# A change to a kernel

A Trainium2 kernel in raw Bass. Each change is traced through the code before it is run; then its result is given, and at the end why.

## The inputs

From the reference program:

~~~python
D_MODEL = 1024
BATCH = 1
SEQ = 512
DEPTH = 1
CHUNK = 64
D_RNN = 1024
RNN_BLOCKS = 16
RNN_BLOCK_DIM = D_RNN // RNN_BLOCKS
CONV_WIDTH = 4
LRU_C = 8.0
N_HEADS = 16
N_KV_HEADS = 4
HEAD_DIM = 64
D_ATTN = N_HEADS * HEAD_DIM
D_KV = N_KV_HEADS * HEAD_DIM
IDX_HEADS = 8
IDX_DIM = 64
TOPK_MAX = 256
D_FF = 4 * D_MODEL
N_BRANCHES = 2
EPS = 1e-6
SPLITS = (D_RNN, D_RNN, D_ATTN, D_KV, D_KV, IDX_HEADS * IDX_DIM, IDX_DIM, IDX_HEADS, N_BRANCHES * D_MODEL)
D_IN = D_RNN + D_RNN + D_ATTN + D_KV + D_KV + IDX_HEADS * IDX_DIM + IDX_DIM + IDX_HEADS + N_BRANCHES * D_MODEL
MEM_LEN = 256
GLA_HEADS = 4
GLA_DK = 64
GLA_DV = 128
GLA_RANK = 16
GLA_TAU = 16.0
GLA_CHUNK = 64
SWA_HEADS = 8
SWA_KV_HEADS = 2
SWA_DH = 64
WINDOW = 128
REL_BUCKETS = 32
REL_MAX_DIST = 128
CROSS_HEADS = 4
CROSS_DH = D_MODEL // CROSS_HEADS
D_FF_2 = 2816
CONV_WIDTH_2 = 3
GLA_KW = GLA_HEADS * GLA_DK
GLA_VW = GLA_HEADS * GLA_DV
SWA_QW = SWA_HEADS * SWA_DH
SWA_KVW = SWA_KV_HEADS * SWA_DH
def setup_inputs(seed=0):
    out = dict(first_inputs(seed))
    for name, value in second_inputs(seed + 1).items():
        if name != "x":
            out[name + "_2"] = value
    return out
def setup_inputs(seed=0):
    import zlib
    import numpy as np
    out = dict(_drawn_inputs(seed))
    spreads = {}
    factors = {'norm1_w': 3.591,
     'rg_ba': 8.0,
     'rg_bx': 8.0,
     'q_norm_w': 8.0,
     'k_norm_w': 8.0,
     'idx_k_norm_w': 6.307,
     'gate_b': 8.0,
     'norm2_w': 2.814,
     'norm_mix_2': 4.761,
     'b_alpha_2': 3.636,
     'gla_gain_2': 8.0,
     'sinks_2': 45.048,
     'norm_cross_2': 8.0,
     'norm_mem_2': 8.0,
     'norm_ffn_2': 15.76,
     'conv_b_2': 32.405,
     'norm_final_2': 8.076}
    for name, (base, spread) in spreads.items():
        noise = np.random.default_rng([zlib.crc32(name.encode()), seed]).standard_normal(out[name].shape)
        drawn = base * np.exp(spread * noise) if base else spread * noise
        out[name] = __import__('jax').numpy.asarray(drawn.astype(out[name].dtype))
    for name, factor in factors.items():
        out[name] = (out[name] * factor).astype(out[name].dtype)
    return out
~~~

## The kernel

This version passes the check below. Parts that the changes do not touch are left out, as marked.

~~~python
from contextlib import ExitStack
import numpy as np
import concourse.bass as bass
from concourse import mybir
F32 = mybir.dt.float32
F32R = mybir.dt.float32r
BF16 = mybir.dt.bfloat16
I32 = mybir.dt.int32
ALU = mybir.AluOpType
ACT = mybir.ActivationFunctionType
AX = mybir.AxisListType.X
ds = bass.ds
P = 128
T = 512
D = 1024
KT = D // P
QT = T // P
MEM = 256
EPS = 1e-6
SLOTS = 4
J_IK = 0
J_IQ = 1
J_K = 5
J_V = 7
J_Q = 9
J_RNN = 17
J_MIX = 33
J_G1 = 49
J_OA = 57
J_OUT = 65
J_FF = 73
J_IN2 = 137
J_OUT2 = 156
J_QC = 164
J_MEM = 172
J_OC = 188
J_FF2 = 196
FF2_GROUPS = (8, 8, 6)
J_END = J_FF2 + 2 * sum(FF2_GROUPS) + 8 * len(FF2_GROUPS)
assert J_END % SLOTS == 0
VEC = {}
NVEC = 0
# ... lines 43 to 48 left out
UNSEEN = -2.0e38
TAKEN = -3.0e38
TOP_K = 128
SEL_ROWS = 32
Y_ATT = 9
MASKED = -1.0e30
GELU_A = 0.7978845608028654
GELU_B = 0.044715
class Steps:
    def __init__(self, eng, sem):
        self.eng, self.sem, self.n, self.more = eng, sem, 0, 0
    def did(self, ins):
        ins.then_inc(self.sem, 1)
        self.n += 1
    def wait(self):
        self.eng.wait_ge(self.sem, self.more + self.n)
    def enter(self, i, per):
        self.more = self.more + i * per
        return self.n
    def leave(self, began, count, per, more):
        assert self.n - began == per, (self.n - began, per)
        self.n, self.more = began + per * count, more
def heads_of_tile(t):
    return (t, 4 + t) if t < 4 else (4 + t, 8 + t)
def build(nc, w_all, x_t, mem_t, vecs, consts, sel_c, rg_w, consts2, row_table, out):
    with ExitStack() as ctx:
        def sb(name, shape, dt=F32):
            return ctx.enter_context(nc.sbuf_tensor(name, shape, dt))
        def sem(name):
            return ctx.enter_context(nc.semaphore(name))
# ... lines 79 to 98 left out
        sq = sb("sq", [P, 2, T])
        acc = sb("acc", [P, T])
        row = acc
        rstd = sb("rstd", [P, T])
        arena = sb("arena", [P, 38, T])
        x = arena[:, 30:38, :]
        def tiles(i, n=1):
            return arena[:, i:i + n, :]
        def flat(ap):
            return ap.rearrange("p a b -> p (a b)")
        p1 = tiles(0, 17)
        score = tiles(17, 3)
        kz = tiles(20, 4)
        vz = tiles(24, 4).rearrange("p g (t c) -> p g t c", c=P)
        keep = flat(tiles(28, 2)).bitcast(BF16).rearrange("p (t c) -> p t c", c=T)
        ikz = tiles(30, 2)
        rel = tiles(32, 2)
        q_raw = tiles(9, 8)
        y_att = tiles(Y_ATT, 8)
        prob = tiles(30, 4)
        prob_t = tiles(34, 4)
        q_now = tiles(17, 2)
        mix = tiles(0, 8)
        gate = arena[:, 19, :]
        sg1 = tiles(20, 8)
        act_t = tiles(0, 2)
        act_s = tiles(2, 2)
        PAD = 8
        rx = [flat(tiles(32, 2))[:, 0:PAD + T], flat(tiles(34, 2))[:, 0:PAD + T]]
        rg = [arena[:, 0, :], arena[:, 1, :]]
        rc = [arena[:, 2, :], arena[:, 3, :]]
# ... lines 130 to 134 left out
        in2 = tiles(0, 19)
        in2_tile = [12] + list(range(12)) + list(range(13, 19))
        c2 = flat(tiles(27, 2))
        w_alpha = c2[:, 0:256]
        rel_rows = c2[:, 256:384]
        bucket = c2[:, 384:768]
        g_qd = tiles(19, 4)
        g_ki = tiles(23, 2)
        g_ke = tiles(25, 2).rearrange("p a b -> p (a b)").rearrange("p (t c) -> p t c", c=256)
        g_bc = tiles(27, 2)
        g_e = arena[:, 29, :]
        g_vt = [arena[:, i, :].rearrange("p (t c) -> p t c", c=P) for i in (27, 28, 29, 0)]
        g_st = flat(tiles(4, 4)).rearrange("p (a n c) -> p a n c", a=2, c=P)
        g_at = [arena[:, i, :] for i in (1, 2, 3, 12)]
        g_o = tiles(23, 4)
        s_kz = tiles(2, 2)
        s_vz = tiles(17, 2).rearrange("p g (t c) -> p g t c", c=P)
        s_bias = flat(tiles(4, 4)).rearrange("p (h c) -> p h c", c=256)
        s_toep = flat(tiles(19, 4)).rearrange("p (h c) -> p h c", c=256)
        s_p = [flat(tiles(i, 2)).rearrange("p (n c) -> p n c", c=256) for i in (19, 21)]
        s_pt = [flat(tiles(i, 2)).rearrange("p (n c) -> p n c", c=P) for i in (27, 0)]
        s_y = tiles(13, 4)
        row_sb = arena[:, 29, :]
        c_q = tiles(0, 8)
        c_k = flat(tiles(8, 4)).rearrange("p (k c) -> p k c", c=MEM)
        c_v = flat(tiles(12, 4)).rearrange("p (e c) -> p e c", c=D)
        c_p = [flat(tiles(i, 2)).rearrange("p (n c) -> p n c", c=MEM) for i in (22, 24)]
        c_pt = [tiles(20, 2), tiles(26, 2)]
        c_vt = flat(tiles(16, 4)).rearrange("p (k c) -> p k c", c=MEM)
        memx = flat(tiles(20, 4)).rearrange("p (k c) -> p k c", c=MEM)
        rstd_m = arena[:, 28, 0:MEM]
# ... lines 166 to 170 left out
        job_ps = [ctx.enter_context(nc.psum_tensor(f"job{i}", [P, T], F32)) for i in range(2)]
        s_ps = [ctx.enter_context(nc.psum_tensor(f"score{i}", [P, T], F32)) for i in range(3)]
        t_ps = [ctx.enter_context(nc.psum_tensor(f"turn{i}", [P, T], F32)) for i in range(2)]
        o_ps = ctx.enter_context(nc.psum_tensor("o", [P, T], F32))
# ... lines 175 to 178 left out
        SEMS = {}
        def s(name):
            if name not in SEMS:
                SEMS[name] = sem(name)
            return SEMS[name]
        def vcol(name, i=0, n=1):
            if isinstance(i, int):
                return vec[:, VEC[name] + i:VEC[name] + i + n]
            return vec[:, ds(i + VEC[name], n)]
        def at(t, i):
            return t[:, i, :] if isinstance(i, int) else flat(t[:, ds(i, 1), :])
        block = ctx.enter_context(nc.Block())
        @block.sync
        def _(sp):
            for sl in range(SLOTS):
                if sl >= 1:
                    sp.wait_ge(x_landed[sl], 16)
                sp.dma_start(raw[:, sl], w_all[sl]).then_inc(raw_landed[sl], 16)
            with sp.Fori(1, J_END // SLOTS) as i:
                for sl in range(SLOTS):
                    sp.wait_ge(s("lo_ready"), i * SLOTS + (sl + 1 - SLOTS))
                    sp.dma_start(raw[:, sl], w_all[ds(i * SLOTS + sl, 1)].rearrange("a p c -> p (a c)")).then_inc(
                        raw_landed[sl], 16)
        @block.gpsimd
        def _(pool):
            nc.gpsimd.memset(rbuf[:], 0.0).then_inc(s("zeroed"), 1)
            with pool.Fori(0, J_END // SLOTS) as i:
                for sl in range(SLOTS):
                    pool.wait_ge(s("hi_ready"), i * SLOTS + (sl + 1))
                    nc.gpsimd.tensor_tensor(w_lo[:, sl], raw[:, sl], w_hi[:, sl].bitcast(F32),
                                            ALU.subtract).then_inc(s("lo_ready"), 1)
# ... lines 210 to 220 left out
        def stat_cols(c):
            return {2: rbuf[:, :, 0:20], 5: rbuf[:, :, 0:8], 7: rbuf[:, 0:2, 0:2]}.get(c, rbuf[:, :, 0:2])
        @block.tensor
        def _(pe):
            mm, tp = nc.tensor.matmul, nc.tensor.transpose
            def block_of(k, kts, hi, lo, n=T, last=7):
                sl, ps = k % SLOTS, job_ps[k % 2]
                for kt in kts:
                    c = slice(kt * P, kt * P + P)
                    mm(ps[:, 0:n], w_hi[:, sl, c], hi[:, kt, 0:n], start=kt == 0, stop=False)
                    mm(ps[:, 0:n], w_hi[:, sl, c], lo[:, kt, 0:n], start=False, stop=False)
                    ins = mm(ps[:, 0:n], w_lo[:, sl, c], hi[:, kt, 0:n], start=False, stop=kt == last)
                return ins
            def open_job(k, m=0):
                pe.wait_ge(s("lo_ready"), 4 * m + (k + 1))
                if not (isinstance(m, int) and k + 4 * m < 2):
                    pe.wait_ge(s("job_taken"), 4 * m + (k - 1))
            def job(k, hi, lo, m=0, n=T, last=7, tiles_ready=None):
                open_job(k, m)
                if tiles_ready is None:
                    block_of(k, range(last + 1), hi, lo, n, last).then_inc(s("job_done"), 1)
                    return
                counts, base = tiles_ready
                for kt in range(last + 1):
                    pe.wait_ge(counts, base + kt + 1)
                    ins = block_of(k, [kt], hi, lo, n, last)
                ins.then_inc(s("job_done"), 1)
            def sum_stat(src, col, rhs):
                for t in range(QT):
                    ins = mm(sums[:, t, col:col + 2], src[:, t * P:t * P + P], rhs, start=True, stop=True)
                return ins
            def turn_stat(c):
                pe.wait_ge(s("st_inv"), c + 1)
                for t in range(QT):
                    ins = tp(s_ps[2][:, t * P:t * P + P], rbuf[:, t, :], ident)
                ins.then_inc(s("st_turn"), 1)
            def spread(t, ps):
                return mm(ps, sel[:, t, :], row[0:SEL_ROWS, :], start=True, stop=True)
            def norm_stat(c, n):
                pe.wait_ge(s("acc_done"), 8 * n + 8)
                sum_stat(acc, 0, ones2).then_inc(s("st_sum"), 1)
            def norm_spread(c, k=None, hi=None, lo=None, n=T):
                if k is not None:
                    open_job(k)
                    block_of(k, range(0, 4), hi, lo, n)
                turn_stat(c)
                if k is not None:
                    block_of(k, range(4, 6), hi, lo, n)
                pe.wait_ge(s("st_row"), c + 1)
                spread(0, t_ps[0][:]).then_inc(s("norm_spread"), 1)
                if k is not None:
                    block_of(k, range(6, 8), hi, lo, n).then_inc(s("job_done"), 1)
# ... lines 273 to 281 left out
            for t in range(QT):
                ins = tp(t_ps[1][:, t * P:t * P + P], p1[:, 0, t * P:t * P + P], ident)
            ins.then_inc(s("iw_turned"), 1)
            pe.wait_ge(s("st_row"), 2)
            pe.wait_ge(s("rstd_ready"), 1)
            spread(0, t_ps[0][:]).then_inc(s("qk_spread"), 1)
            job(J_IQ + 3, a_hi, a_lo)
            job(J_K, a_hi, a_lo)
            job(J_K + 1, a_hi, a_lo)
            pe.wait_ge(s("ik_landed"), 16)
            pe.wait_ge(s("job_taken"), 5)
            for n in range(24):
                t, h = 1 + n // 8, n % 8
                if n >= 3:
                    pe.wait_ge(s("idx_relu"), n - 2)
                mm(s_ps[n % 3][:, 0:P * (t + 1)], p1[:, J_IQ + h // 2, t * P:t * P + P],
                   ikz[:, h % 2, 0:P * (t + 1)], start=True, stop=True).then_inc(s("idx_mm"), 1)
            job(J_V, a_hi, a_lo)
            job(J_V + 1, a_hi, a_lo)
            pe.wait_ge(s("qk_sq"), 2)
            sum_stat(sq[:, 1], 0, halves).then_inc(s("qk_sum"), 1)
            with pe.Fori(0, 2) as i:
                for k in range(4):
                    job(J_Q + k, a_hi, a_lo, m=i)
                    pe.wait_ge(s("qk_sq"), 4 * i + (k + 3))
                    for t in range(QT):
                        ins = mm(o_ps[:, ds(i * 8 + (t * 32 + 2 * k + 2), 2)], sq[:, k % 2, t * P:t * P + P],
                                 halves, start=True, stop=True)
                    ins.then_inc(s("qk_sum"), 1)
            turn_v = [t_ps[0], t_ps[1]]
            pe.wait_ge(s("iw_ready"), 1)
            for c in range(2):
# ... lines 314 to 323 left out
            for n in range(10):
                if n >= 4:
                    pe.wait_ge(s("qk_normed"), n - 3)
                spread(n, (t_ps + s_ps)[n % 4][:]).then_inc(s("qk_spread"), 1)
            def rnn_gates(u, i):
                pe.wait_ge(s("conv_done"), i * 2 + (u + 1))
                pe.wait_ge(s("rgw_landed"), (i + 1) * 16)
                for c in range(2):
                    ins = mm(rnn_ps[u][c][:], rgw[:, u, c * P:c * P + P], rc[u], start=True, stop=True)
                ins.then_inc(s("rnn_mm"), 1)
            def rnn_body(i, ahead):
                job(J_RNN + 2, a_hi, a_lo, m=i)
                job(J_RNN + 3, a_hi, a_lo, m=i)
                rnn_gates(0, i)
                if ahead:
                    job(J_RNN + 4, a_hi, a_lo, m=i)
                    rnn_gates(1, i)
                    job(J_RNN + 5, a_hi, a_lo, m=i)
# ... lines 342 to 345 left out
            def head(kvt, i, hh):
# ... lines 347 to 350 left out
                def scores(qt, ps):
                    w = P * (qt + 1)
                    mm(ps[:, 0:w], identb[:], keep[:, qt, 0:w], start=True, stop=False)
                    mm(ps[:, 0:w], q_now[:, u, qt * P:qt * P + P], kz[:, 2 * kvt + half, 0:w],
                       start=False, stop=True).then_inc(s("att_mm"), 1)
                if half == 0:
                    pe.wait_ge(s("q_copied"), i * 2 + (kvt * 4 + u + 1))
# ... lines 358 to 399 left out
            def jobs8(k, hi, lo, m=0, tiles_ready=None, n=T, last=7):
                with pe.Fori(0, 2) as i:
                    for c in range(4):
                        job(k + c, hi, lo, m=i + m, n=n, last=last, tiles_ready=tiles_ready if c == 0 else None)
# ... lines 404 to 420 left out
            def in2_jobs(first, n):
                for k in range(J_IN2 + first, J_IN2 + first + n):
                    job(k, b_hi, b_lo)
# ... lines 424 to 427 left out
            pe.wait_ge(s("c2_landed"), 16)
            pe.wait_ge(s("job_taken"), J_IN2 + 1)
            mm(s_ps[2][:, 0:384], rel_rows, bucket, start=True, stop=True).then_inc(s("rel_mm"), 1)
            for c in range(2):
                ins = mm(s_ps[c][:], w_alpha[:, c * P:c * P + P], in2[:, 12, :], start=True, stop=True)
            ins.then_inc(s("gla_z"), 1)
            in2_jobs(3, 7)
            pe.wait_ge(s("job_taken"), J_IN2 + 9)
            for h in range(4):
                if h == 2:
# ... lines 438 to 450 left out
            def gla_products(h):
                for t in range(QT):
                    c = slice(t * P, t * P + P)
                    ins = mm((s_ps + s_ps)[h][:, c], g_ki[:, h // 2, c], g_qd[:, h, c], start=True, stop=True)
                ins.then_inc(s("gla_att"), 1)
# ... lines 456 to 489 left out
            for h in range(4):
# ... lines 491 to 493 left out
                ins = sum_stat(sq[:, h % 2], 2 * h, ones2)
                ins.then_inc(s("st_sum") if h == 3 else s("go_sum"), 1)
            pe.wait_ge(s("job_taken"), J_OUT2)
            for t in range(QT):
                ins = tp(t_ps[0][:, t * P:t * P + P], in2[:, 18, t * P:t * P + P], ident)
            ins.then_inc(s("sv_turned"), 1)
            def bias_band(c):
                mm(t_ps[(c + 1) % 2][:], flip, s_toep[:, 2 * c:2 * c + 2, :], start=True, stop=True).then_inc(
                    s("bias_mm"), 1)
            def go_spread(h):
                spread(h, job_ps[h % 2][:]).then_inc(s("go_spread"), 1)
            pe.wait_ge(s("toep_landed"), 16)
            bias_band(0)
            turn_stat(5)
            pe.wait_ge(s("swa_values"), 1)
            bias_band(1)
            for c in (2, 3):
                pe.wait_ge(s("bias_ready"), c - 1)
                bias_band(c)
            banks = ((s_ps[0], s_ps[1]), (s_ps[2], o_ps))
            def swa_scores(n):
                t, half = n // 2, n % 2
                if n >= 2:
                    pe.wait_ge(s("swa_s"), n - 1)
                for b in range(QT):
                    k0 = max(b - 1, 0) * P
                    c0 = b % 2 * 256 + (P if b == 0 else 0)
                    ins = mm(banks[n % 2][b // 2][:, c0:b % 2 * 256 + 256], in2[:, 13 + t, b * P:b * P + P],
                             s_kz[:, half, k0:(b + 1) * P], start=True, stop=True)
                ins.then_inc(s("swa_mm"), 1)
            pe.wait_ge(s("swa_keys"), 1)
            swa_scores(0)
            pe.wait_ge(s("st_row"), 6)
            go_spread(0)
            go_spread(1)
            swa_scores(1)
            for h in (2, 3):
                pe.wait_ge(s("go_normed"), h - 1)
                go_spread(h)
            for n in range(8):
                t, half = n // 2, n % 2
                pe.wait_ge(s("swa_prob"), n + 1)
                if n >= 1:
                    pe.wait_ge(s("swa_pt"), 2 * n)
                for c in range(2):
                    for b in (2 * c, 2 * c + 1):
                        for e in range(2):
                            if b == 0 and e == 0:
                                continue
                            ins = tp(t_ps[c][:, (b % 2 * 2 + e) * P:(b % 2 * 2 + e + 1) * P],
                                     s_p[n % 2][:, b, e * P:e * P + P], ident)
                    ins.then_inc(s("swa_turn"), 1)
                if n < 6:
                    swa_scores(n + 2)
                pe.wait_ge(s("swa_pt"), 2 * n + 2)
                if n == 0:
                    pe.wait_ge(s("go_normed"), 4)
                if half == 0 and t >= 2:
                    pe.wait_ge(s("swa_out"), t - 1)
                for b in range(QT):
                    for e in range(2):
                        if b == 0 and e == 0:
                            continue
                        ins = mm(job_ps[t % 2][:, b * P:b * P + P], s_vz[:, half, b - 1 + e, :],
                                 s_pt[n % 2][:, 2 * b + e, :], start=half == 0 and b == 0,
                                 stop=half == 1 and b == 3 and e == 1, skip_group_check=True)
                ins.then_inc(s("swa_pv"), 1)
            pe.wait_ge(s("swa_out"), 4)
            jobs8(J_OUT2, a_hi, a_lo, tiles_ready=(s("y2lo_ready"), 0))
# ... lines 563 to 579 left out
            def cross_scores(c):
                if c >= 2:
                    pe.wait_ge(s("cr_exp"), 4 * (c - 1))
                for q in range(QT):
                    for e in range(2):
                        ins = mm(banks[c % 2][q // 2][:, q % 2 * 256:q % 2 * 256 + 256],
                                 c_q[:, 2 * c + e, q * P:q * P + P], c_k[:, 2 * c + e, :],
                                 start=e == 0, stop=e == 1)
                ins.then_inc(s("cr_mm"), 1)
# ... lines 589 to 648 left out
        def _(act):
            fn = nc.scalar.activation
            def split(k, m=0):
                sl = k % SLOTS
                act.wait_ge(raw_landed[sl], 16 * m + 16 * (k // SLOTS + 1))
                if not (isinstance(m, int) and k + 4 * m < SLOTS):
                    act.wait_ge(s("job_done"), 4 * m + (k - 3))
                fn(w_hi[:, sl], raw[:, sl], ACT.Copy).then_inc(s("hi_ready"), 1)
            def root(c):
                act.wait_ge(s("st_ms"), c + 1)
                fn(stat_cols(c), stat_cols(c), ACT.Sqrt).then_inc(s("st_root"), 1)
            def rows(c):
                act.wait_ge(s("st_turn"), c + 1)
                fn(row[:], s_ps[2][:], ACT.Copy).then_inc(s("st_row"), 1)
            def take_rstd(n, dst=None, w=T):
                act.wait_ge(s("norm_spread"), n)
                fn(rstd[:] if dst is None else dst, t_ps[0][:, 0:w], ACT.Copy).then_inc(s("rstd_ready"), 1)
            def square_tile(n, f, src):
                if 8 * n + f >= 2:
                    act.wait_ge(s("acc_done"), max(8 * n + f - 1, 1))
                fn(sq[:, f % 2, :], src, ACT.Square).then_inc(s("sq_ready"), 1)
            def prep(n, f, name, hi):
                square_tile(n, f, x[:, f, :])
                fn(hi[:, f, :], x[:, f, :], ACT.Copy, scale=vcol(name, f)).then_inc(s("xhi_ready"), 1)
            def load_x():
                for c in range(4):
                    act.dma_start(x[:, 2 * c:2 * c + 2, :],
                                  x_t[2 * c:2 * c + 2].rearrange("k p t -> p k t")).then_inc(x_landed[c], 16)
# ... lines 677 to 680 left out
            act.wait_ge(s("vec_landed"), 16)
            fn(small[:, 0:8], vcol("lam", 0, 8), ACT.Abs).then_inc(s("lam_step"), 1)
            act.wait_ge(s("lam_step"), 1)
            fn(small[:, 0:8], small[:, 0:8], ACT.Exp, scale=-1.0).then_inc(s("lam_step"), 1)
            act.wait_ge(s("lam_step"), 2)
            fn(small[:, 0:8], small[:, 0:8], ACT.Ln, bias=1.0).then_inc(s("lam_step"), 1)
            for f in range(8):
                act.wait_ge(x_landed[f // 2], 16)
                fn(a_hi[:, f, :], x[:, f, :], ACT.Copy, scale=vcol("norm1", f)).then_inc(s("xhi_ready"), 1)
                if f == 0:
                    split(0)
# ... lines 692 to 696 left out
            split(4)
            rows(0)
            take_rstd(1)
            split(5)
            act.wait_ge(s("job_taken"), 1)
            act.wait_ge(s("acc_done"), 8)
            fn(sq[:, 0, :], p1[:, 0, :], ACT.Square).then_inc(s("qk_sq"), 1)
            split(6)
            root(1)
            rows(1)
            act.wait_ge(s("iw_turned"), 1)
            fn(iw, t_ps[1][:].rearrange("p (t c) -> p t c", c=P)[:, :, 64:72], ACT.Copy,
               scale=float((64 ** -0.5) * (8 ** -0.5))).then_inc(s("iw_ready"), 1)
            split(7)
            act.wait_ge(s("ik_normed"), 1)
            act.dma_start(ikz[64:128, 1, :], ikz[0:64, 0, :]).then_inc(s("ik_landed"), 16)
            split(8)
            split(9)
            for n in range(24):
                t = 1 + n // 8
                act.wait_ge(s("idx_mm"), n + 1)
                if n >= 2:
                    act.wait_ge(s("idx_acc"), n - 1)
                fn(rel[:, n % 2, 0:P * (t + 1)], s_ps[n % 3][:, 0:P * (t + 1)], ACT.Relu).then_inc(s("idx_relu"), 1)
                if n == 12:
                    act.wait_ge(s("job_taken"), J_K + 1)
                    fn(sq[:, 1, :], p1[:, J_K, :], ACT.Square).then_inc(s("qk_sq"), 1)
            split(10)
            act.wait_ge(s("job_taken"), J_K + 2)
            fn(sq[:, 0, :], p1[:, J_K + 1, :], ACT.Square).then_inc(s("qk_sq"), 1)
            split(11)
            with act.Fori(0, 2) as i:
                for c in range(4):
                    split(J_Q + 3 + c, i)
                    act.wait_ge(s("job_taken"), i * 4 + (J_Q + c + 1))
                    act.wait_ge(s("qk_sum"), i * 4 + (c + 1))
                    fn(sq[:, (c + 1) % 2, :], at(p1, i * 4 + (J_Q + c)), ACT.Square).then_inc(s("qk_sq"), 1)
            act.wait_ge(s("kv_zeroed"), 2)
            for c in range(2):
# ... lines 736 to 743 left out
            def conv_head(u, i):
                act.wait_ge(s("job_taken"), i * 4 + (J_RNN + 2 * u + 1))
                f = i * 2 + u
                fn(rc[u], rx[u][:, PAD:PAD + T], ACT.Identity, scale=vcol("conv_w", f + 24),
                   bias=vcol("conv_b", f)).then_inc(s("conv_head"), 1)
            def gelu_square(u, i):
                act.wait_ge(s("job_taken"), i * 4 + (J_RNN + 2 * u + 2))
                fn(sq[:, u, :], rg[u], ACT.Square).then_inc(s("gelu_sq"), 1)
            def rnn_decay(u, i):
                f, n = i * 2 + u, i * 2 + (u + 1)
                act.wait_ge(s("rnn_mm"), n)
                fn(rr[u], rnn_ps[u][0][:], ACT.Tanh, scale=0.5, bias=half_ba_at(f)).then_inc(s("act_step"), 1)
                fn(ri[u], rnn_ps[u][1][:], ACT.Tanh, scale=0.5, bias=half_bx_at(f)).then_inc(s("rnn_tanh"), 1)
                act.wait_ge(s("rnn_tanh"), n)
                fn(ra[u], rr[u], ACT.Exp, scale=half_lam_at(f), bias=half_lam_at(f)).then_inc(s("act_step"), 1)
                fn(rr[u], rr[u], ACT.Tanh, scale=neg_half_lam_at(f), bias=neg_half_lam_at(f)).then_inc(
                    s("rnn_a"), 1)
            def scol(c0, f):
                return small[:, ds(f + c0, 1)]
            def half_lam_at(f):
                return scol(16, f)
            def neg_half_lam_at(f):
                return scol(24, f)
            def half_ba_at(f):
                return scol(32, f)
            def half_bx_at(f):
                return scol(40, f)
# ... lines 771 to 794 left out
            def q_copy(tile):
                for u in range(2):
                    fn(q_now[:, u, :], at(q_raw, tile + u), ACT.Copy).then_inc(s("q_copied"), 1)
# ... lines 798 to 803 left out
            def two_pairs(kvt, i):
                for hh in range(4):
# ... lines 806 to 824 left out
                    else:
                        act.wait_ge(s("att_pv"), i * 4 + (n + 2))
                        fn(at(arena, f + Y_ATT), o_ps[:], ACT.Copy).then_inc(s("att_out"), 1)
            with act.Fori(0, 2) as i:
                two_pairs(0, i)
# ... lines 830 to 852 left out
            def ff_hidden(c, g, i):
                n = g * 8 + i * 4 + (c + 1)
                act.wait_ge(s("job_taken"), g * 16 + i * 4 + (J_FF + c + 1))
                fn(act_s[:, c % 2, :], act_t[:, c % 2, :], ACT.Square).then_inc(s("ff_sq"), 1)
                fn(at(a_hi, i * 4 + c), act_t[:, c % 2, :], ACT.Square).then_inc(s("fhi_ready"), 1)
# ... lines 858 to 956 left out
            def bias_copy(c):
                act.wait_ge(s("bias_mm"), c + 1)
                fn(s_bias[:, 2 * c:2 * c + 2, :], t_ps[(c + 1) % 2][:].rearrange("p (h c) -> p h c", c=256),
                   ACT.Copy).then_inc(s("bias_ready"), 1)
# ... lines 961 to 969 left out
            def swa_exp(n):
                t, half = n // 2, n % 2
                head = t + 4 * half
                act.wait_ge(s("swa_max"), n + 1)
                fn(w_snk[half], w_max[half], ACT.Exp, bias=vcol("sinks", head)).then_inc(s("swa_exp"), 1)
                for b in range(QT):
                    fn(s_p[half][:, b, :], s_p[half][:, b, :], ACT.Exp, bias=w_max[half][:, b:b + 1],
                       accum_out=w_sum[half][:, b:b + 1]).then_inc(s("swa_exp"), 1)
            def swa_probabilities(n):
                half = n % 2
                act.wait_ge(s("swa_inv"), n + 1)
                for b in range(QT):
                    ins = fn(s_p[half][:, b, :], s_p[half][:, b, :], ACT.Copy, scale=w_inv[half][:, b:b + 1])
                ins.then_inc(s("swa_prob"), 1)
# ... lines 984 to 1003 left out
            for f in range(8):
                fn(a_hi[:, f, :], g_o[:, f, :] if f < 4 else s_y[:, f - 4, :], ACT.Copy).then_inc(s("y2hi"), 1)
            for f in range(8):
                split(J_OUT2 + 3 + f)
# ... lines 1008 to 1018 left out
            for f in range(8):
# ... lines 1020 to 1023 left out
                fn(sq[:, f % 2, 0:MEM], memx[:, f, :], ACT.Square).then_inc(s("memsq"), 1)
                fn(a_hi[:, f, 0:MEM], memx[:, f, :], ACT.Copy, scale=vcol("mem", f)).then_inc(s("memhi"), 1)
            split(J_MEM + 3)
            root(7)
# ... lines 1028 to 1036 left out
            def cross_exp(c):
                act.wait_ge(s("cr_max"), c + 1)
                for q in range(QT):
                    fn(c_p[c % 2][:, q, :], bank2[c % 2][q // 2][:, q % 2 * 256:q % 2 * 256 + 256], ACT.Exp,
                       bias=w_max[c % 2][:, q:q + 1], scale=1 / 16,
                       accum_out=w_sum[c % 2][:, q:q + 1]).then_inc(s("cr_exp"), 1)
            def cross_probabilities(c):
                act.wait_ge(s("cr_inv"), c + 1)
                for q in range(QT):
                    ins = fn(c_p[c % 2][:, q, :], c_p[c % 2][:, q, :], ACT.Copy, scale=w_inv[c % 2][:, q:q + 1])
                ins.then_inc(s("cr_prob"), 1)
# ... lines 1048 to 1069 left out
            def ff2_pair(p, job0, i, f, m):
                for u in range(2):
                    act.wait_ge(s("job_taken"), i * 4 + (job0 + u + 1))
                    col = i * 2 + (22 * u + p)
                    fn(f_c[u], f_u[u][:, PAD:PAD + T], ACT.Identity, scale=vcol("conv_w2", col + 88),
                       bias=vcol("conv_b2", col)).then_inc(s("f_head"), 1)
                act.wait_ge(s("f_conv"), i * 4 + (2 * m + 1))
                fn(f_s, f_c[0], ACT.Silu).then_inc(s("f_silu"), 1)
                act.wait_ge(s("f_prod"), i * 2 + (m + 1))
                fn(at(a_hi, i * 2 + f), f_h, ACT.Copy).then_inc(s("hhi_ready"), 1)
# ... lines 1080 to 1116 left out
        def _(dve):
            v = nc.vector
            st = Steps(dve, s("dve_step"))
            did, settle = st.did, st.wait
            def stt(out_, a, sc, b, op0=ALU.mult, op1=ALU.mult):
                return v.scalar_tensor_tensor(out=out_, in0=a, scalar=sc, in1=b, op0=op0, op1=op1)
            def tt(out_, a, b, op):
                return v.tensor_tensor(out_, a, b, op)
            def ts(out_, a, s1, s2=None, op0=ALU.mult, op1=ALU.bypass):
                if s2 is None:
                    return v.tensor_scalar(out_, a, s1, None, op0)
                return v.tensor_scalar(out_, a, s1, s2, op0, op1)
            def done(k, m=0):
                dve.wait_ge(s("job_done"), 4 * m + (k + 1))
            def take(k, dst, m=0, w=T, by=None):
                done(k, m)
                tt(dst, job_ps[k % 2][:, 0:w], rstd[:] if by is None else by, ALU.mult).then_inc(s("job_taken"), 1)
            def inverse(c, parts):
                dve.wait_ge(s("st_sum"), c + 1)
                for n, (dst, src, a, b) in enumerate(parts):
                    ins = ts(dst, src, a, b, ALU.mult, ALU.add)
                    if n < len(parts) - 1:
                        did(ins)
                ins.then_inc(s("st_ms"), 1)
                dve.wait_ge(s("st_root"), c + 1)
                v.reciprocal(stat_cols(c), stat_cols(c)).then_inc(s("st_inv"), 1)
            def norm_inverse(c):
                inverse(c, [(rbuf[:, :, 0:2], sums[:, :, 0:2], 1.0 / D, EPS)])
            def add_square(n, f):
                dve.wait_ge(s("sq_ready"), 8 * n + f + 1)
                if f == 0:
                    v.tensor_copy(acc[:], sq[:, 0, :]).then_inc(s("acc_done"), 1)
                else:
                    dve.wait_ge(s("acc_done"), 8 * n + f)
                    tt(acc[:], acc[:], sq[:, f % 2, :], ALU.add).then_inc(s("acc_done"), 1)
            def prep(n, f, name, hi, lo):
                add_square(n, f)
                lo_part(n, f, name, hi, lo)
            def lo_part(n, f, name, hi, lo):
                dve.wait_ge(s("xhi_ready"), 8 * n + f + 1)
                stt(lo[:, f, :], x[:, f, :], vcol(name, f), hi[:, f, :].bitcast(F32), ALU.mult,
                    ALU.subtract).then_inc(s("xlo_ready"), 1)
# ... lines 1159 to 1163 left out
                add_square(0, f)
            dve.wait_ge(s("const_landed"), 32)
            v.tensor_copy(identb[:], ident).then_inc(s("identb_ready"), 1)
            did(ts(small[:, 8:16], vcol("lam", 0, 8), -1.0, 0.0, ALU.mult, ALU.max))
            dve.wait_ge(s("lam_step"), 3)
            settle()
            did(tt(small[:, 8:16], small[:, 8:16], small[:, 0:8], ALU.add))
            settle()
            did(ts(half_lam, small[:, 8:16], -4.0))
            did(ts(neg_half_lam, small[:, 8:16], 4.0))
            did(ts(half_ba, vcol("ba", 0, 8), 0.5))
            did(ts(half_bx, vcol("bx", 0, 8), 0.5))
            ts(half_gb, vcol("gate_b", 0, 16), 0.5).then_inc(s("params_ready"), 1)
            v.memset(kz, 0.0).then_inc(s("kv_zeroed"), 1)
            v.memset(vz, 0.0).then_inc(s("kv_zeroed"), 1)
            did(v.memset(ikz, 0.0))
            dve.wait_ge(s("zeroed"), 1)
            norm_inverse(0)
            dve.wait_ge(s("rstd_ready"), 1)
            take(J_IK, p1[:, 0, :])
            take(J_IQ, p1[:, 1, :])
            take(J_IQ + 1, p1[:, 2, :])
            inverse(1, [(rbuf[:, :, 0:2], sums[:, :, 0:2], 1.0 / 64, EPS)])
            take(J_IQ + 2, p1[:, 3, :])
            dve.wait_ge(s("qk_spread"), 1)
            dve.wait_ge(s("job_taken"), 1)
            settle()
            stt(ikz[0:64, 0, :], p1[0:64, 0, :], vcol("ikn")[0:64], t_ps[0][0:64, :]).then_inc(s("ik_normed"), 1)
            for k in (J_IQ + 3, J_K, J_K + 1):
                take(k, p1[:, k, :])
            dve.wait_ge(s("iw_ready"), 1)
            for n in range(24):
                t, h = 1 + n // 8, n % 8
                w = P * (t + 1)
                dve.wait_ge(s("idx_relu"), n + 1)
                if h == 0:
                    ts(score[:, t - 1, 0:w], rel[:, n % 2, 0:w], iw[:, t, h:h + 1]).then_inc(s("idx_acc"), 1)
                else:
                    dve.wait_ge(s("idx_acc"), n)
                    stt(score[:, t - 1, 0:w], rel[:, n % 2, 0:w], iw[:, t, h:h + 1], score[:, t - 1, 0:w],
                        ALU.mult, ALU.add).then_inc(s("idx_acc"), 1)
            dve.wait_ge(s("idx_acc"), 24)
            for t in (1, 2, 3):
# ... lines 1207 to 1232 left out
            for n in range(10):
# ... lines 1234 to 1239 left out
                else:
                    q = p1[:, J_Q + n - 2, :]
                    stt(q, q, vcol("qn"), ps[:]).then_inc(s("qk_normed"), 1)
            def conv_tail(u, i):
                for j in range(3):
                    dve.wait_ge(s("conv_head"), i * 2 + (u + 1)) if j == 0 else settle()
                    ins = stt(rc[u], rx[u][:, PAD - 3 + j:PAD - 3 + j + T], vcol("conv_w", i * 2 + (u + 8 * j)),
                              rc[u], ALU.mult, ALU.add)
                    if j < 2:
                        did(ins)
                ins.then_inc(s("conv_done"), 1)
            def rnn_pair(i, ahead):
# ... lines 1252 to 1265 left out
                for u in range(2):
# ... lines 1267 to 1269 left out
                    settle()
                    stt(rt[u], rt[u], 1.0, rr[u], ALU.add, ALU.mult).then_inc(s("rnn_m"), 1)
                    dve.wait_ge(s("conv_done"), n)
                    did(stt(ri[u], ri[u], 1.0, rc[u], ALU.add, ALU.mult))
# ... lines 1274 to 1278 left out
                for u in range(2):
# ... lines 1280 to 1284 left out
                    settle()
                    stt(rt[u], sq[:, u, :], 0.5, rr[u]).then_inc(s("rnn_y"), 1)
                for u in range(2):
                    n = i * 2 + (u + 1)
# ... lines 1289 to 1303 left out
            for kvt in range(2):
                with dve.Fori(0, 2) as i:
                    began = st.enter(i, 20)
                    for hh in range(4):
                        n, half, f = kvt * 8 + hh, hh % 2, i * 2 + (kvt * 4 + hh // 2)
                        order = (3, 1, 0, 2)
                        def row_max(e):
                            qt = order[e]
                            w, ps = P * (qt + 1), (s_ps[2], s_ps[1], s_ps[2], s_ps[0])[qt]
                            dve.wait_ge(s("att_mm"), i * 16 + (4 * n + e + 1))
                            v.tensor_reduce(nmax[:, qt:qt + 1], ps[:, 0:w], AX, ALU.max,
                                            negate=True).then_inc(s("att_max"), 1)
                        def probabilities(e):
                            qt = order[e]
                            w = P * (qt + 1)
                            dve.wait_ge(s("att_exp"), i * 16 + (4 * n + e + 1))
                            did(v.reciprocal(rinv[:, qt:qt + 1], rsum[:, qt:qt + 1]))
                            settle()
                            ts(prob[:, qt, 0:w], prob[:, qt, 0:w], rinv[:, qt:qt + 1]).then_inc(s("att_prob"), 1)
# ... lines 1323 to 1349 left out
            with dve.Fori(0, 2) as i:
                began = st.enter(i, 0)
                for c in range(4):
# ... lines 1353 to 1355 left out
                    dve.wait_ge(s("sg_ready"), n)
                    stt(at(sg1, f), at(sg1, f), 1.0, job_ps[(J_OA + c) % 2][:], ALU.add, ALU.mult).then_inc(
                        s("job_taken"), 1)
                    dve.wait_ge(s("job_taken"), i * 4 + (J_OA + c + 1))
# ... lines 1360 to 1364 left out
            def add_to_x(k, f):
                done(k)
                tt(x[:, f, :], x[:, f, :], job_ps[k % 2][:], ALU.add).then_inc(s("job_taken"), 1)
                dve.wait_ge(s("job_taken"), k + 1)
# ... lines 1369 to 1372 left out
            def ff_hidden(c, g, i):
                n = g * 8 + i * 4 + (c + 1)
                k, m = J_FF + c, g * 4 + i
                done(k, m)
                if not (isinstance(g, int) and g == 0 and i == 0 and c < 2):
                    dve.wait_ge(s("fhi_ready"), g * 8 + i * 4 + (c - 1))
                stt(act_t[:, c % 2, :], job_ps[k % 2][:], 0.0, rstd[:], ALU.max, ALU.mult).then_inc(
                    s("job_taken"), 1)
                dve.wait_ge(s("fhi_ready"), n)
                tt(at(a_lo, i * 4 + c), act_s[:, c % 2, :], at(a_hi, i * 4 + c).bitcast(F32),
                   ALU.subtract).then_inc(s("flo_ready"), 1)
            def ff_down(c, g, i):
                done(J_FF + 8 + c, g * 4 + i)
                xf = at(x, i * 4 + c)
                tt(xf, xf, job_ps[(J_FF + c) % 2][:], ALU.add).then_inc(s("job_taken"), 1)
# ... lines 1388 to 1409 left out
            def take_in2(first, n=1):
                for k in range(first, first + n):
                    take(J_IN2 + k, in2[:, in2_tile[k], :])
# ... lines 1413 to 1415 left out
            for c in range(2):
                ts(g_bc[:, c, :], s_ps[c][:], vcol("b_alpha", c), 0.0, ALU.add, ALU.min).then_inc(
                    s("z_min"), 1)
            take_in2(3)
# ... lines 1420 to 1440 left out
            for c in range(2):
                take_in2(6 + c)
                dve.wait_ge(s("gla_exp"), 3 * c + 1) if c == 0 else dve.wait_ge(s("gk_end"), 1)
                bc8 = g_bc[:, c, :].rearrange("p (n c) -> p n c", c=64)
                tt(sq[:, 1, :].rearrange("p (n c) -> p n c", c=64),
# ... lines 1446 to 1460 left out
            for h in range(4):
# ... lines 1462 to 1464 left out
                v.copy_predicated(g_at[h].rearrange("p (t c) -> p t c", c=P),
                                  in_chunk.bitcast(I32).unsqueeze(1).to_broadcast([P, QT, P]),
                                  (s_ps + s_ps)[h][:].rearrange("p (t c) -> p t c", c=P)).then_inc(
                    s("at_ready"), 1)
            dve.wait_ge(s("gla_dec"), 1)
# ... lines 1470 to 1473 left out
                    settle()
                if n in (2, 4, 6):
                    take_in2(12 + n // 2)
                for h in range(4):
                    r = slice(64 * (h % 2), 64 * (h % 2) + 64)
                    new, add = g_st[r, h // 2, n + 1, :], t_ps[n % 2][r, h * P:h * P + P]
                    if n == 0:
                        ins = v.tensor_copy(new, add)
                    else:
                        ins = stt(new, g_st[r, h // 2, n, :], g_dec[r, h // 2, n:n + 1], add, ALU.mult, ALU.add)
                    if h < 3:
                        did(ins)
                ins.then_inc(s("state_taken"), 1)
            take_in2(16, 3)
            dve.wait_ge(s("go_ready"), 4)
            did(v.memset(s_kz, 0.0))
            settle()
            did(v.tensor_copy(s_kz[0:64, 0, :], in2[0:64, 17, :]))
            v.tensor_copy(s_kz[64:128, 1, :], in2[64:128, 17, :]).then_inc(s("swa_keys"), 1)
            inverse(5, [(rbuf[:, :, 0:8], sums[:, :, 0:8], 1.0 / P, EPS)])
            dve.wait_ge(s("sv_turned"), 1)
            dve.wait_ge(s("swa_keys"), 1)
            v.memset(s_vz, 0.0).then_inc(s("swa_zero"), 1)
            def go_norm(h):
                dve.wait_ge(s("go_spread"), h + 1)
                did(stt(g_o[:, h, :], g_o[:, h, :], vcol("gla"), job_ps[h % 2][:]))
                dve.wait_ge(s("gr_silu"), h + 1)
                settle()
                tt(g_o[:, h, :], g_o[:, h, :], in2[:, 8 + h, :], ALU.mult).then_inc(s("go_normed"), 1)
            dve.wait_ge(s("bias_ready"), 4)
            for u in range(2):
                did(v.memset(s_p[u][:, 0, 0:P], MASKED))
            banks = ((s_ps[0], s_ps[1]), (s_ps[2], o_ps))
            def swa_max(n):
                t, half = n // 2, n % 2
                head, pp, bank = t + 4 * half, s_p[half], banks[half]
                dve.wait_ge(s("swa_mm"), n + 1)
                if n >= 2:
                    dve.wait_ge(s("swa_turn"), 2 * (n - 1))
# ... lines 1513 to 1516 left out
                stt(pp[:, 2:4, :], bank[1][:].rearrange("p (b c) -> p b c", c=256), 0.125,
                    bias.unsqueeze(1).to_broadcast([P, 2, 256]), ALU.mult, ALU.add).then_inc(s("swa_s"), 1)
                settle()
                dve.wait_ge(s("swa_s"), n + 1)
                did(v.tensor_reduce(w_max[half], pp, AX, ALU.max))
                settle()
                ts(w_max[half], w_max[half], vcol("sinks", head), -1.0, ALU.max, ALU.mult).then_inc(
                    s("swa_max"), 1)
            def swa_inverse(n):
                half = n % 2
                dve.wait_ge(s("swa_exp"), 5 * n + 5)
                did(tt(w_inv[half], w_sum[half], w_snk[half], ALU.add))
                settle()
                v.reciprocal(w_inv[half], w_inv[half]).then_inc(s("swa_inv"), 1)
# ... lines 1531 to 1567 left out
            def cross_max(c):
                dve.wait_ge(s("cr_mm"), c + 1)
                for b in range(2):
                    did(v.tensor_reduce(w_max[c % 2][:, 2 * b:2 * b + 2],
                                        banks[c % 2][b][:].rearrange("p (q c) -> p q c", c=MEM), AX, ALU.max))
                settle()
                ts(w_max[c % 2], w_max[c % 2], -1.0 / 16).then_inc(s("cr_max"), 1)
            def cross_inverse(c):
                dve.wait_ge(s("cr_exp"), 4 * c + 4)
                v.reciprocal(w_inv[c % 2], w_sum[c % 2]).then_inc(s("cr_inv"), 1)
# ... lines 1578 to 1596 left out
            def ff2_pair(p, job0, i, f, m):
                for u in range(2):
                    take(job0 + u, f_u[u][:, PAD:PAD + T], m=i)
                    dve.wait_ge(s("job_taken"), i * 4 + (job0 + u + 1))
                    for j in range(2):
                        dve.wait_ge(s("f_head"), i * 4 + (2 * m + u + 1)) if j == 0 else settle()
                        ins = stt(f_c[u], f_u[u][:, PAD - 2 + j:PAD - 2 + j + T],
                                  vcol("conv_w2", i * 2 + (44 * j + 22 * u + p)), f_c[u], ALU.mult, ALU.add)
# ... lines 1605 to 1639 left out
            for f in range(8):
                stt(o_out[:, f, :], x[:, f, :], vcol("final", f), rstd[:]).then_inc(s("out_ready"), 1)
def pack(w, cols=None):
    k, c = w.shape
    if c % P:
        w = np.concatenate([w, np.zeros((k, P - c % P), w.dtype)], axis=1)
    return w.reshape(k // P, P, -1, P).transpose(2, 1, 0, 3).reshape(-1, P, k)
def columns(a):
    return a.reshape(-1, P).T
def interleave(a, b):
    return np.stack([a, b], axis=1).reshape((-1,) + a.shape[1:])
# ... lines 1651 to 1726 left out
def kernel(**inputs):
    import concourse.bacc as bacc
    from concourse.bass_utils import run_bass_kernel_spmd
    nc = bacc.Bacc("TRN2", target_bir_lowering=False, num_devices=1)
    arrays = {k: np.ascontiguousarray(v) for k, v in layout({k: np.asarray(v) for k, v in inputs.items()}).items()}
    args = {k: nc.dram_tensor(k, v.shape, F32, kind="ExternalInput").ap() for k, v in arrays.items()}
    row_table = nc.dram_tensor("row_table", (8, 384), F32, kind="Internal").ap()
    out = nc.dram_tensor("out_t", (KT, P, T), F32, kind="ExternalOutput").ap()
    build(nc, row_table=row_table, out=out, **args)
    r = run_bass_kernel_spmd(nc, [arrays], core_ids=[0])
    y = np.asarray(r.results[0]["out_t"])
    return np.ascontiguousarray(y.reshape(D, T).T)[None]
~~~

## The check

Each version is built for the chip and then run in the instruction-level simulator with its race detector on. The run must end, and the outputs must be finite and agree with the reference within bounds. A version can fail by a data race, a semaphore race, a deadlock, NaN or inf, wrong values, a read of memory that it has not written, or a refusal by the build. The simulator fills memory that was never written with NaN and refuses most reads of bytes that still belong to an earlier tile.

## Change 1, to the kernel above

~~~diff
--- before.py
+++ after.py
@@ -111,7 +111,7 @@
         kz = tiles(20, 4)
         vz = tiles(24, 4).rearrange("p g (t c) -> p g t c", c=P)
         keep = flat(tiles(28, 2)).bitcast(BF16).rearrange("p (t c) -> p t c", c=T)
-        ikz = tiles(30, 2)
+        ik_rows = arena[:, 30, :]
         rel = tiles(32, 2)
         q_raw = tiles(9, 8)
         y_att = tiles(Y_ATT, 8)
@@ -147,7 +147,7 @@
         g_st = flat(tiles(4, 4)).rearrange("p (a n c) -> p a n c", a=2, c=P)
         g_at = [arena[:, i, :] for i in (1, 2, 3, 12)]
         g_o = tiles(23, 4)
-        s_kz = tiles(2, 2)
+        s_k = arena[:, 2, :]
         s_vz = tiles(17, 2).rearrange("p g (t c) -> p g t c", c=P)
         s_bias = flat(tiles(4, 4)).rearrange("p (h c) -> p h c", c=256)
         s_toep = flat(tiles(19, 4)).rearrange("p (h c) -> p h c", c=256)
@@ -294,8 +294,9 @@
                 t, h = 1 + n // 8, n % 8
                 if n >= 3:
                     pe.wait_ge(s("idx_relu"), n - 2)
-                mm(s_ps[n % 3][:, 0:P * (t + 1)], p1[:, J_IQ + h // 2, t * P:t * P + P],
-                   ikz[:, h % 2, 0:P * (t + 1)], start=True, stop=True).then_inc(s("idx_mm"), 1)
+                r = slice(64 * (h % 2), 64 * (h % 2) + 64)
+                mm(s_ps[n % 3][:, 0:P * (t + 1)], p1[r, J_IQ + h // 2, t * P:t * P + P],
+                   ik_rows[r, 0:P * (t + 1)], start=True, stop=True).then_inc(s("idx_mm"), 1)
             job(J_V, a_hi, a_lo)
             job(J_V + 1, a_hi, a_lo)
             pe.wait_ge(s("qk_sq"), 2)
@@ -511,22 +512,27 @@
                 pe.wait_ge(s("bias_ready"), c - 1)
                 bias_band(c)
             banks = ((s_ps[0], s_ps[1]), (s_ps[2], o_ps))
-            def swa_scores(n):
+            def swa_block(n, b):
                 t, half = n // 2, n % 2
-                if n >= 2:
-                    pe.wait_ge(s("swa_s"), n - 1)
+                r = slice(64 * half, 64 * half + 64)
+                k0 = max(b - 1, 0) * P
+                c0 = b % 2 * 256 + (P if b == 0 else 0)
+                return mm(banks[half][b // 2][:, c0:b % 2 * 256 + 256], in2[r, 13 + t, b * P:b * P + P],
+                          s_k[r, k0:(b + 1) * P], start=True, stop=True)
+            def swa_scores(t):
+                if t >= 1:
+                    pe.wait_ge(s("swa_s"), 2 * t)
                 for b in range(QT):
-                    k0 = max(b - 1, 0) * P
-                    c0 = b % 2 * 256 + (P if b == 0 else 0)
-                    ins = mm(banks[n % 2][b // 2][:, c0:b % 2 * 256 + 256], in2[:, 13 + t, b * P:b * P + P],
-                             s_kz[:, half, k0:(b + 1) * P], start=True, stop=True)
+                    ins = swa_block(2 * t, b)
+                    if b == QT - 1:
+                        ins.then_inc(s("swa_mm"), 1)
+                    ins = swa_block(2 * t + 1, b)
                 ins.then_inc(s("swa_mm"), 1)
             pe.wait_ge(s("swa_keys"), 1)
             swa_scores(0)
             pe.wait_ge(s("st_row"), 6)
             go_spread(0)
             go_spread(1)
-            swa_scores(1)
             for h in (2, 3):
                 pe.wait_ge(s("go_normed"), h - 1)
                 go_spread(h)
@@ -543,8 +549,8 @@
                             ins = tp(t_ps[c][:, (b % 2 * 2 + e) * P:(b % 2 * 2 + e + 1) * P],
                                      s_p[n % 2][:, b, e * P:e * P + P], ident)
                     ins.then_inc(s("swa_turn"), 1)
-                if n < 6:
-                    swa_scores(n + 2)
+                if half == 1 and n < 6:
+                    swa_scores(t + 1)
                 pe.wait_ge(s("swa_pt"), 2 * n + 2)
                 if n == 0:
                     pe.wait_ge(s("go_normed"), 4)
@@ -709,7 +715,7 @@
                scale=float((64 ** -0.5) * (8 ** -0.5))).then_inc(s("iw_ready"), 1)
             split(7)
             act.wait_ge(s("ik_normed"), 1)
-            act.dma_start(ikz[64:128, 1, :], ikz[0:64, 0, :]).then_inc(s("ik_landed"), 16)
+            act.dma_start(ik_rows[64:128, :], ik_rows[0:64, :]).then_inc(s("ik_landed"), 16)
             split(8)
             split(9)
             for n in range(24):
@@ -1176,7 +1182,6 @@
             ts(half_gb, vcol("gate_b", 0, 16), 0.5).then_inc(s("params_ready"), 1)
             v.memset(kz, 0.0).then_inc(s("kv_zeroed"), 1)
             v.memset(vz, 0.0).then_inc(s("kv_zeroed"), 1)
-            did(v.memset(ikz, 0.0))
             dve.wait_ge(s("zeroed"), 1)
             norm_inverse(0)
             dve.wait_ge(s("rstd_ready"), 1)
@@ -1188,7 +1193,7 @@
             dve.wait_ge(s("qk_spread"), 1)
             dve.wait_ge(s("job_taken"), 1)
             settle()
-            stt(ikz[0:64, 0, :], p1[0:64, 0, :], vcol("ikn")[0:64], t_ps[0][0:64, :]).then_inc(s("ik_normed"), 1)
+            stt(ik_rows[0:64, :], p1[0:64, 0, :], vcol("ikn")[0:64], t_ps[0][0:64, :]).then_inc(s("ik_normed"), 1)
             for k in (J_IQ + 3, J_K, J_K + 1):
                 take(k, p1[:, k, :])
             dve.wait_ge(s("iw_ready"), 1)
@@ -1486,10 +1491,7 @@
                 ins.then_inc(s("state_taken"), 1)
             take_in2(16, 3)
             dve.wait_ge(s("go_ready"), 4)
-            did(v.memset(s_kz, 0.0))
-            settle()
-            did(v.tensor_copy(s_kz[0:64, 0, :], in2[0:64, 17, :]))
-            v.tensor_copy(s_kz[64:128, 1, :], in2[64:128, 17, :]).then_inc(s("swa_keys"), 1)
+            v.tensor_copy(s_k, in2[:, 17, :]).then_inc(s("swa_keys"), 1)
             inverse(5, [(rbuf[:, :, 0:8], sums[:, :, 0:8], 1.0 / P, EPS)])
             dve.wait_ge(s("sv_turned"), 1)
             dve.wait_ge(s("swa_keys"), 1)
~~~

### Trace

1. Hunks in order.
   - `ikz` (tiles 30-31) becomes `ik_rows` (tile 30).
   - `s_kz` (tiles 2-3) becomes `s_k` (tile 2).
   - Index matmuls contract 64 rows `r`, banks `s_ps[n % 3]`, semaphore `idx_mm`.
   - `swa_scores(t)` issues both halves interleaved, on banks s_ps[0], s_ps[1] and s_ps[2], o_ps, and waits on `swa_s` 2t.
   - The separate `swa_scores(1)` after the go spreads is gone.
   - In the loop, scores are issued only at odd n.
   - The ACT DMA copies rows 0:64 to 64:128 of `ik_rows`.
   - The DVE memset of `ikz` is dropped, and its normalised write is retargeted.
   - The DVE memset of `s_kz`, a `settle()` and two half copies become one `v.tensor_copy(s_k, in2[:, 17, :])`.

2. Index operands. For h = 0, rows 0:64 of p1 meet rows 0:64 of `ik_rows`. For h = 1, rows 64:128 meet the DMA copy. Both operands start on the same partition, 0 or 64, which are legal row positions. The zeros formerly cancelled the other half, so the sums are equal. `stt` writes rows 0:64, the DMA writes rows 64:128, and PE waits `ik_landed` 16. No unwritten row is read.

3. Do two row tiles meet in one bank in the index loop? The Trainium skill's PSUM page says that different row tiles writing one bank at once collide. n=0 and n=1 use banks 0 and 1 with different rows. n=3 (rows 64:128) returns to bank 0, used by n=0 (rows 0:64), but first waits `idx_relu` 1, which follows `idx_mm` 1. n=23 returns to the bank of n=20 after `idx_relu` 21. Every reuse is separated by a completed read.

4. Removed `did(v.memset(ikz, 0.0))`. The step count falls by one on both sides, since `Steps` counts as it issues. The next `settle()` covers the earlier steps. The `stt` into `ik_rows` reads p1 tile 0 after `job_taken` 1 and t_ps[0] after `qk_spread` 1. Tile 30 overlaps x tile 0. Its readers feed the first jobs through `a_hi` and `a_lo`, whose results are already taken, and the norm sum through `sq`, which DVE has waited for. This site is ordered.

5. SWA row tiles. `swa_block(0, b)` goes to s_ps[0] or s_ps[1], and `swa_block(1, b)` to s_ps[2] or o_ps, so concurrent row tiles use different banks. Block (0,1) follows (0,0) in the same bank with the same row tile. The columns match the old ones: b=0 writes 128:256, b=1 writes 256:512. `swa_mm` for the even half sits on its last matmul, and the next increment is on the odd half's last, giving 1 then 2.

6. s_ps[2] is now written by `swa_scores(0)` before `pe.wait_ge(s("st_row"), 6)`. Earlier `turn_stat(5)` filled s_ps[2], which ACT's `rows(5)` reads. Is that read finished? PE has by then waited `swa_values` 1 and `bias_ready` 2. If `rows(5)` precedes `bias_copy(1)` on ACT, `bias_ready` 2 covers it. The ACT sequence is in omitted lines 961-969, so this stays open. For o_ps, earlier readers are partly unseen; the printed lines do not decide it.

7. Loop progress. n=0: PE waits `swa_prob` 1, turns (`swa_turn` 2), issues no scores and waits `swa_pt` 2. n=1: PE waits `swa_prob` 2, turns, then `swa_scores(1)` waits `swa_s` 2 and brings `swa_mm` to 3 and 4. n=5: `swa_scores(3)` waits `swa_s` 6. Previously scores 2 were issued at n=0. Now `swa_max(2)`, which needs `swa_mm` 3, cannot pass before `swa_prob` 2, hence before `swa_inverse(1)`. If DVE issues `swa_max(2)` before `swa_inverse(1)`, the two engines wait for ever. That order is in omitted lines 1531-1567, so a hang is possible but undecided.

8. The DVE hunk at `s_k`. The sequence is now `take_in2(16, 3)`, `dve.wait_ge(s("go_ready"), 4)`, `v.tensor_copy(s_k, in2[:, 17, :])`. `in2_tile` is [12], then 0..11 for jobs 1..12, then 13..18 for jobs 13..18. So job 17 writes tile 17, exactly the copy's source. That write is `tt(dst, job_ps..., rstd, MULT)` with an increment of `job_taken`. For completion of job J_IN2+17, `job_taken` must reach J_IN2+18 = 155.

9. Which wait orders this read after that write? The old code had `did(v.memset(s_kz, 0.0))` and then `settle()`. The memset stood later in DVE's strict FIFO, so its completion implied that the takes had completed. Both lines are gone. The `done(k)` in take 18 waits `job_done` 156. PE's `open_job` for job 18 waits `job_taken` J_IN2+17 = 154, which covers only the take of job 16. So take 18 proves nothing about take 17.

10. Could `go_ready` 4 carry it? On PE, `pe.wait_ge(s("job_taken"), J_OUT2)`, value 156, is what proves that take 18 and take 17 landed. It stands after the four `sum_stat` calls over the GLA output squares, hence after the outputs those squares come from. PE's visible route to `go_ready` therefore does not pass through that wait. An earlier equivalent wait could lie in lines 456-489 or the omitted ACT lines, but the later explicit one would then be needless.

11. Does same-engine order suffice? The vector-engine page of the Trainium skill says that the drain does not make a same-engine read-after-write safe, and that a semaphore is needed. It also measured that one intervening DVE op removes the staleness, and take 18 does intervene, so the silicon value may be right. Yet the kernel guards such pairs explicitly, with `dve.wait_ge(s("job_taken"), k + 1)` in `add_to_x` and `settle()` elsewhere. A detector judging by semaphores finds none here.

12. Remaining accesses. `s_k` covers tile 2, formerly `g_at[1]`. `go_ready` 4 stood in front of the first overwrite before and still does. Tile 3 is no longer touched here. `swa_keys` 1 covers the full 128-row copy before PE reads it.

13. Weighing. The first fault is the unordered DVE read of `in2[:, 17, :]` after the take that writes it, since the removed memset and `settle()` were the only visible ordering. It would be reported on any schedule, before the SWA loop. Behind it come a possible hang from the later scores and a possible early overwrite of s_ps[2], both resting on unseen lines. The forecast is a data race.

Verdict before the run: it fails with a data race (chance of passing: 17 in 100).

### Result

The version failed with a data race.

~~~text
RaceCondition: Single-core race (core 0)
READ(arena) without proper synchronization with prior op WRITE(arena) which is DVE instruction #819, but this READ is only synchronized with DVE instructions through #818.
Prior Instruction I-10054 : DVE TensorTensor wait:S[job_done]>=155 out=[dt.float32@arena_set+8704:[[19456, 128], [1, 512]]] in=[dt.float32@job0_set:[[512, 128], [1, 512]], dt.float32@rstd_set:[[512, 128], [1, 512]]] op=AluOpType.mult  update:S[job_taken]++1
Current Instruction I-10058 : DVE TensorCopy wait:S[go_ready]>=4 out=[dt.float32@arena_set+1024:[[19456, 128], [1, 512]]] in=[dt.float32@arena_set+8704:[[19456, 128], [1, 512]]]  update:S[swa_keys]++1
~~~

## Trying a fix

Steps 8 to 11 found this fault. I-10058 reads tile 17 (offset 8704) with only `go_ready` 4, synchronised through DVE #818; its writer is #819, I-10054, with `job_done` 155. The copy needs a `job_taken` wait; `J_OUT2`, 156, counts every take issued.

~~~diff
--- before.py
+++ after.py
@@ -1492,4 +1492,5 @@
             take_in2(16, 3)
             dve.wait_ge(s("go_ready"), 4)
+            dve.wait_ge(s("job_taken"), J_OUT2)
             v.tensor_copy(s_k, in2[:, 17, :]).then_inc(s("swa_keys"), 1)
             inverse(5, [(rbuf[:, :, 0:8], sums[:, :, 0:8], 1.0 / P, EPS)])
~~~

The wait counts the takes of jobs 0 to 155, the write of tile 17 included. All of them stand earlier on DVE, so the wait ends and leaves no `job_taken` increment uncounted. The hidden risk is the score loop: `swa_scores(1)` now follows `swa_prob` 2, and a DVE order with `swa_max(2)` ahead of `swa_inverse(1)` would deadlock. The early write of `s_ps[2]` is the smaller risk. Passing is about even. Chance of passing: 50 in 100.

The patched version passed the check.

The run confirms that the missing order on tile 17 was the fault; the patched version was not run on a chip. The patch cures it, with slightly more order than needed: `job_taken` 155 would cover the take that writes tile 17, and 156 also waits for the take of tile 18. The removed memset stood behind both takes, so its `settle()` had implied the same order. The deadlock and the `s_ps[2]` race that the forecast feared, both on the strength of left-out lines, did not occur.

## Why change 1 failed

A DVE read of bytes that an earlier DVE instruction wrote needs a wait or an explicit drain that proves that write complete. Before the change, the memset of `s_kz` stood behind the takes in DVE order, so awaiting its increment with `settle()` implied that they had finished.

On a chip, the Trainium skill's vector-engine page asks for a semaphore on same-engine read-after-write, but measured that one intervening DVE op removes the staleness. The take of tile 18 intervenes, so only the checker likely objects; not run on a chip.

The trace in hindsight. Steps 8 and 9 decided it, and both hold: they named the tile, the removed lines and the `job_taken` value that no wait in front of the DVE copy reaches. Step 10 leaned partly on omitted lines about `go_ready`; the message settles that this wait did not cover the take. Steps 6 and 7 rested on left-out lines. The patched version keeps the same early write to `s_ps[2]` and the same later scores, so in the simulator neither a race over that bank nor the hang occurs; neither was run on a chip.

To carry over. When a change deletes an instruction together with the step wait after it, list the earlier same-engine writes whose completion that wait also proved. Then check each remaining access to those bytes for an explicit drain or a semaphore value that proves its own writer complete, through the writer's increment or that of a later compute instruction on the same engine.
